# Forward pass of a four-layer transformer with attention and feed-forward blocks

A Trainium2 kernel in Tile, and a series of changes to it. Each change is traced through the code, then its result is given.

The kernel emits a chain of layers in which projections run on TensorE as three products of high and low float32r halves (`mm3`), accumulated in PSUM. In `layer0`, `group_attn` takes one query tile of 128 tokens and four heads at a time: `scores` and `softmax` produce `p`, `transpose_p` moves it through the `pt` banks, and `pair_mm` accumulates the product with the values in `pv`. Python generators such as `project1`, `project_u` and `mod_quad` are advanced between attention steps, so that projection and modulation work is placed among them in the code. PSUM is handed out by tag, with one spare bank `x` that `spare[0]` lends to a tag. Dependencies and slot waits are derived from the order in which the code writes and reads each tile.

## The inputs

The reference program's inputs, by name, type and shape:

~~~text
x: float32 [1, 512, 1024]
c: float32 [1, 1024]
ctx: float32 [1, 256, 1024]
c_ctx: float32 [1024]
w_mod: float32 [2, 1024, 6144]
b_mod: float32 [2, 6144]
g_pre_mix: float32 [2, 1024]
g_post_mix: float32 [2, 1024]
g_pre_ffn: float32 [2, 1024]
g_post_ffn: float32 [2, 1024]
we_in: float32 [1, 1024, 1280]
we_out: float32 [1, 1024, 1024]
we_q_gain: float32 [1, 64]
we_k_gain: float32 [1, 64]
we_pool: float32 [1, 4, 128, 128]
we_pool_scale: float32 [1, 512]
wo_in: float32 [1, 1024, 1536]
wo_out: float32 [1, 1024, 1024]
wo_sink: float32 [1, 16]
w_ffn_in: float32 [2, 1024, 5632]
w_ffn_out: float32 [2, 2816, 1024]
norm_mix_2: float32 [2, 1024]
norm_ffn_2: float32 [2, 1024]
norm_final_2: float32 [1024]
ev_w_in_2: float32 [1, 1024, 3048]
ev_kv_gain_2: float32 [1, 128]
ev_w_uk_2: float32 [1, 8, 64, 128]
ev_w_uv_2: float32 [1, 8, 128, 64]
ev_lambda_2: float32 [1, 4, 64]
ev_subln_2: float32 [1, 128]
ev_w_out_2: float32 [1, 1024, 1024]
od_w_in_2: float32 [1, 1024, 2608]
od_cmp_pe_2: float32 [1, 2, 32, 64]
od_cmp_w1_2: float32 [1, 2, 2048, 128]
od_cmp_w2_2: float32 [1, 2, 128, 64]
od_w_out_2: float32 [1, 1024, 1024]
ffn_w_gate_2: float32 [2, 1024, 2816]
ffn_w_up_2: float32 [2, 1024, 2816]
ffn_w_down_2: float32 [2, 2816, 1024]
~~~

## The kernel

This version passes the check below. Parts that the changes do not touch are left out, as marked.

~~~python
import math
import numpy as np
import concourse.bass as bass
import concourse.tile as tile
from concourse import mybir
F32 = mybir.dt.float32
F32R = mybir.dt.float32r
BF16 = mybir.dt.bfloat16
I32 = mybir.dt.int32
AF = mybir.ActivationFunctionType
OP = mybir.AluOpType
AX = mybir.AxisListType
D = 1024
KT = 8
NF = 22
FPARTS = ((0, 8), (8, 16), (16, 22))
NEG = -1.0e30
EPS = 1e-6
def _rope_tables(pos, dim):
    inv = np.float32(10000.0) ** (-np.arange(0, dim, 2, dtype=np.float32) / np.float32(dim))
    ang = pos.astype(np.float32)[:, None] * inv[None, :].astype(np.float32)
    return np.cos(ang).astype(np.float32), np.sin(ang).astype(np.float32)
def _tok(t):
    return np.ascontiguousarray(t.reshape(4, 128, -1).transpose(1, 0, 2))
# ... lines 25 to 65 left out
def _chunk(w, cols, ktr=4):
    w = w[:, cols] if not isinstance(cols, slice) else w[:, cols]
    n = w.shape[1]
    k = w.shape[0] // 128 // ktr
    return np.ascontiguousarray(w.reshape(k, ktr, 128, n).transpose(0, 2, 1, 3)).reshape(k, 128, ktr * n)
def _r(a, n):
    return np.arange(a, a + n)
def _cols(v):
    return np.ascontiguousarray(v.reshape(-1, 128).T)
def _ffn_layout(gate, up, down):
    g = gate.reshape(8, 128, NF, 128)
    u = up.reshape(8, 128, NF, 128)
    wi = np.stack([g, u], 3).transpose(2, 1, 0, 3, 4)
    wi = np.ascontiguousarray(wi).reshape(NF, 128, 2048)
    d = down.reshape(NF, 128, 2, 512).transpose(2, 1, 0, 3)
    return wi, np.ascontiguousarray(d)
def layout(i):
# ... lines 83 to 106 left out
    o["qk_gain"] = np.concatenate([np.tile(i["we_q_gain"][0], 4), i["we_k_gain"][0]])[None, :]
# ... lines 108 to 159 left out
    def __init__(self, tiles):
        self.tiles = tiles
    def __getitem__(self, at):
        p, k, tok = at
        if isinstance(k, slice):
            i = k.start // 4
            return self.tiles[i][p, k.start - 4 * i:k.stop - 4 * i, tok]
        return self.tiles[k // 4][p, k % 4, tok]
def emit(tc, a, out, layers=(0, 1, 2, 3), dbg=None):
    nc = tc.nc
    P = 128
    V, S, G, T = nc.vector, nc.scalar, nc.gpsimd, nc.tensor
    opened = []
    def open_pool(name, side=None):
        kw = {} if side is None else {"side": side}
        m = tc.tile_pool(name=name, bufs=1, reuse_waits="tile", **kw)
        p = m.__enter__()
        opened.append(m)
        return m, p
    def close(m):
        opened.remove(m)
        m.__exit__(None, None, None)
    mps = tc.tile_pool(name="psum", bufs=1, space=bass.MemoryType.PSUM)
# ... lines 183 to 187 left out
    _, hp = open_pool("hp")
    turn = {"mm": 0, "s": 0, "pt": 0, "pv": 0}
    spare = ["mm"]
    banks = {"mm": 1, "s": 3, "pt": 2, "pv": 1}
    def bank(tag):
        k = tag
        if spare[0] == tag:
            turn[tag] += 1
            if turn[tag] % (banks[tag] + 1) == 0:
                k = "x"
        return ps.tile([P, 512], F32, tag=k, name=tag, bufs=banks.get(k, 1))
    def mm_tile():
        return bank("mm")
    def s_tile():
        return bank("s")
    def pt_tile():
        return bank("pt")
    def pv_tile():
        return bank("pv")
    def raw_tile():
        return wp.tile([P, 2048], F32, tag="raw", name="raw", bufs=2)
    def big():
        return wp.tile([P, D], F32, tag="big", name="big", bufs=2)
    def scratch(n):
        return wp.tile([P, D], BF16, tag="scr", name="scr", bufs=1)[:, :n]
    def t2(tag="t2", bufs=3):
        return wp.tile([P, 512], F32, tag=tag, name=tag, bufs=bufs)
    def col(n=1, tag="c", bufs=6, dt=F32):
        return sm.tile([P, 8], dt, tag=tag, name=tag, bufs=bufs)[:, :n]
    narrow = col
    def ts(tt, w=128):
        return slice(tt * w, tt * w + w)
    ident = cst.tile([P, P], F32, name="ident")
    nc.sync.dma_start(ident, a["ident"])
    identb = cst.tile([P, P], BF16, name="identb")
    V.tensor_copy(identb, ident)
    maskb = cst.tile([P, 2, P], BF16, name="maskb")
    UP, LO = maskb[:, 0, :], maskb[:, 1, :]
# ... lines 226 to 228 left out
    def copy(dst, src, scale=None):
        S.activation(dst, src, AF.Copy, **({} if scale is None else {"scale": scale}))
    def sub(dst, x, y):
        V.tensor_tensor(dst, x, y, OP.subtract)
    def split(hi, lo, src):
        copy(hi, src)
        sub(lo, src, hi)
    def rstd(ss, n, mult=1.0, eps=EPS):
        w = ss.shape[-1]
        def col(w, tag, bufs=6):
            if w <= 8:
                return narrow(w, tag, bufs)
            return sm.tile([P, 16], F32, tag=tag + "w", name=tag, bufs=1 + (tag == "nz"))[:, :w]
# ... lines 242 to 256 left out
    def unit(src, k, c, p=None, bufs=4):
        n = k * c
        p = wp if p is None else p
        hi = p.tile([P, 1024], F32R, tag="wh", name="wh", bufs=bufs)[:, :n].rearrange("p (k c) -> p k c", k=k)
        lo = p.tile([P, 1024], F32R, tag="wl", name="wl", bufs=bufs)[:, :n].rearrange("p (k c) -> p k c", k=k)
        split(hi, lo, src)
        return hi, lo
# ... lines 264 to 274 left out
    def mm3(o, x, w, start, stop):
        T.matmul(o, x[0], w[0], start=start, stop=False)
        T.matmul(o, x[0], w[1], start=False, stop=False)
        T.matmul(o, x[1], w[0], start=False, stop=stop)
    def gemm_tok(o, h, tok, w):
        n = len(w)
        for kt in range(n):
            mm3(o, (h[0][:, kt, tok], h[1][:, kt, tok]), w[kt], kt == 0, kt == n - 1)
    def issue(mms, first=True, last=True):
        for k, (o, l, r) in enumerate(mms):
            T.matmul(o, l, r, start=first and k == 0, stop=last and k == len(mms) - 1, skip_group_check=True)
    def square_sum(x, n):
        ss = col()
        S.activation(scratch(n), x, AF.Square, accum_out=ss)
        return ss
    def to_h(xn, h, tok, evac):
        for half in range(2):
            pt = pt_tile()
            for j in range(4):
                T.transpose(pt[:, ts(j)], xn[:, ts(4 * half + j)], ident)
            evac(pt, slice(4 * half, 4 * half + 4))
    def prenorm(xt, h, tok, grow):
        r = rstd(square_sum(xt, D), D)
        xn = big()
        V.scalar_tensor_tensor(xn, xt, r, grow, op0=OP.mult, op1=OP.mult)
        def evac(pt, k):
            split(h[0][:, k, tok], h[1][:, k, tok], pt.rearrange("p (a b) -> p a b", a=4))
        to_h(xn, h, tok, evac)
# ... lines 303 to 315 left out
    def g_row(name, k, p):
        g = p.tile([P, D], F32, tag="grow", name="grow", bufs=1)
        nc.sync.dma_start(g, a[name][k:k + 1].to_broadcast([P, D]))
        return g
    def new_h(p=None, n=512):
        p = hp if p is None else p
        return tuple(p.tile([P, KT, n], F32R, tag=f"h{x}", name=f"h{x}") for x in "hl")
    def out_last(l, hid, f0, fp, put, after):
        nk = len(hid)
        ws = []
        for half in range(2):
            w = []
            for k0 in range(0, nk, 4):
# ... lines 329 to 333 left out
                for u in range(0, m, 2):
                    if half and k0 + u == nk - 2:
                        for j in range(2):
                            p = tuple(fp.tile([P, 512], F32R, tag=f"h{x}", name=f"h{x}", bufs=8) for x in "hl")
# ... lines 338 to 352 left out
    def ffn(l, h, ntt, fp, put, pump=lambda: None, after=None):
        n = ntt * 128
        for part, (f0, f1) in enumerate(FPARTS):
            hid = []
            for f in range(f0, f1):
# ... lines 358 to 371 left out
                t = fp.tile([P, n], F32, tag="t", name="t", bufs=3)
# ... lines 373 to 375 left out
                hh, hl = (fp.tile([P, n], F32R, tag=f"h{x}", name=f"h{x}", bufs=8) for x in "hl")
# ... lines 377 to 408 left out
    TILES = [(tt, half) for tt in range(4) for half in range(2)]
    def out_proj(names, otf, steps, op, put, both=True):
        w, last, o2 = {}, None, {}
        def parts(step):
# ... lines 413 to 417 left out
            o2[tt] = tuple(op.tile([P, KT, P], F32R, tag=f"o{x}", name="o", bufs=2) for x in "hl")
# ... lines 419 to 442 left out
        def v3(t):
            return t.rearrange("p (h d) -> p h d", h=nh)
        def v5(t):
            return t.rearrange("p (h s r q) -> p h s r q", h=nh, s=sub2, r=2)
# ... lines 447 to 452 left out
    def dup(x, n):
        d = t2("dup", 2)[:, :128 * n]
        G.tensor_scalar(d.rearrange("p (n a w) -> p n a w", n=n, a=2),
                        x.rearrange("p (n w) -> p n w", n=n)[:, :, None, :].to_broadcast([P, n, 2, 64]),
                        1.0, None, op0=OP.mult)
        return d
    def q_stacks(pt, qs, nq, tok, scale=0.125):
        v = pt.rearrange("p (j t) -> p j t", t=P)[:, 0:nq // 2, :]
        for b in range(2):
            q, o = slice(64 * b, 64 * b + 64), slice(64 - 64 * b, 128 - 64 * b)
            copy(qs[q, b::2, tok], v[q], scale)
            V.scalar_tensor_tensor(qs[o, b::2, tok], v[q], scale, qs[q, b::2, tok], op0=OP.mult, op1=OP.subtract)
# ... lines 465 to 474 left out
    def runs(bl):
        i = 0
        while i < len(bl):
            j = i + 1
            while j < len(bl) and bl[j][0] is bl[i][0] and bl[j][2] == bl[j - 1][2] + 128:
                j += 1
            yield i, j
            i = j
    def scores(qs, h, q0, blocks):
        res = []
        cuts = [0, len(blocks)]
        if len(blocks) > 4:
            cuts.insert(1, min(4, next(runs(blocks))[1]))
        for b0, b1 in zip(cuts, cuts[1:]):
            bl = blocks[b0:b1]
# ... lines 490 to 502 left out
    def softmax(banks, pp, pmax, pbufs, sink=None, gate=None, norm=True):
# ... lines 504 to 511 left out
        p = pp.tile([P, 128 * pmax], F32, tag="p", name="p", bufs=pbufs)
# ... lines 513 to 535 left out
    def transpose_p(p, nblk, dst):
        for b0 in range(0, nblk, 4):
            n = min(4, nblk - b0)
            pt = pt_tile()
            for j in range(n):
                T.transpose(pt[:, ts(j)], p[:, ts(b0 + j)], ident)
            copy(dst[:, b0:b0 + n, :], pt[:, :n * 128].rearrange("p (b q) -> p b q", b=n))
    def pair_mm(pv, v, pt, first, last):
        for b in range(2):
            T.matmul(pv[64 * b:64 * b + 64, :], v, pt[:, b, :], start=first, stop=last, skip_group_check=True)
    def group_attn(qs, q0, branches, pp, nbmax, dst, pre=None, pbufs=4, ptbufs=3):
        pv = pv_tile()[:, :256]
        for pair in range(2):
            o = pv[:, ts(pair)]
            first = True
            if pre is not None:
                pair_mm(o, pre[0], pre[1][:, 2 * pair:2 * pair + 2, :], True, False)
                first = False
            for bi, br in enumerate(branches):
                nblk = len(br["blocks"])
                pt = pp.tile([P, nbmax, 2, P], F32, tag="pt", name="pt", bufs=ptbufs)[:, :nblk]
                for s in range(2):
                    h = 2 * pair + s
                    banks = scores(qs, h, q0, br["blocks"])
                    p, _, _ = softmax(banks, pp, nbmax, pbufs, br["sink"](h) if "sink" in br else None,
                                   br["gate"](h) if "gate" in br else None)
                    transpose_p(p, nblk, pt[:, :, s, :])
                for b, blk in enumerate(br["blocks"]):
                    pair_mm(o, blk[4], pt[:, b], first, bi == len(branches) - 1 and b == nblk - 1)
                    first = False
        copy(dst, pv.rearrange("p (a q) -> p a q", a=2))
    def rope_table(p, name, hd):
        t = p.tile([P, 2, 4, hd], F32, name=name)
        nc.sync.dma_start(t, a[name])
        return t
    def causal(ks, kl, v, qt, diag=UP):
        return [(ks, kl, 128 * kt, diag if kt == qt else None, v(kt)) for kt in range(qt + 1)]
    def layer3(x, h):
        m3, p3 = open_pool("l3")
        otf = p3.tile([P, KT, 512], F32, name="otf")
        m3b, p3 = open_pool("l3b")
        gates = p3.tile([P, 4, 48], F32, name="gates")
        tab = rope_table(p3, "rope64", 64)
        ksc = p3.tile([P, 4, 32], F32R, name="ksc")
        klc = p3.tile([P, 4, 32], F32R, name="klc")
        vc = p3.tile([32, 4, 64], F32, name="vc")
        cmask = p3.tile([P, 4, 32], BF16, name="cmask")
        cvalid = p3.tile([P, 4, 1], F32, name="cvalid")
        nc.sync.dma_start(cvalid, a["cmp_valid"])
        mc, pc = open_pool("l3c")
        cm = pc.tile([P, 4, 32], F32, name="cm")
        nc.sync.dma_start(cm, a["cmp_mask"])
        V.tensor_copy(cmask, cm)
        pe = pc.tile([P, 2, 16], F32, name="pe")
        nc.sync.dma_start(pe, a["cmp_pe"])
        w2 = pc.tile([P, 3, 64], F32, name="w2")
        nc.sync.dma_start(w2, a["cmp_w2"])
        for kv in range(2):
            tp = pc.tile([P, 4, 512], F32, name=f"tp{kv}")
# ... lines 595 to 630 left out
            y = pc.tile([P, 4, 32], F32, name=f"y{kv}")
# ... lines 632 to 642 left out
        close(mc)
        spare[0] = "pt"
        mg, pg = open_pool("l3g")
        def project(g):
            qs = pg.tile([P, 4, 512], F32R, tag="qs", name="qs", bufs=2)
            ks = pg.tile([P, 2, 512], F32R, tag="ks", name="ks", bufs=2)
            kl = pg.tile([P, 2, 512], F32R, tag="kl", name="kl", bufs=2)
            vt = pg.tile([P, 4, 2, 64], F32, tag="vt", name="vt", bufs=2)
            yield qs, [(ks[:, b, :], kl[:, b, :]) for b in range(2)], vt
            w = chunk(f"l3_in{g}", 512)
            for tt in range(4):
# ... lines 654 to 659 left out
                yield
        nxt = project(0)
        ops = next(nxt)
        for _ in nxt:
            pass
        for g in range(4):
            qs, kb, vt = ops
            if g < 3:
                nxt = project(g + 1)
                ops = next(nxt)
            for qt in range(4):
                gt = gates[:, qt, 12 * g:12 * g + 12]
# ... lines 672 to 693 left out
                pch = pg.tile([32, 4, P], F32, tag="pc", name="pc", bufs=2)
# ... lines 695 to 697 left out
                group_attn(qs, ts(qt).start, brs, pg, 4, otf[:, 2 * g:2 * g + 2, ts(qt)], (vc[:, g, :], pch))
                next(nxt, None)
        spare[0] = "mm"
        close(mg)
        close(m3b)
        return m3, otf
    A_SCALE = 96 ** -0.5
    def layer2(x, h):
        m2, p2 = open_pool("l2")
        otfb = p2.tile([P, 4, 512], F32, name="otfb")
        def otfa(dt, p=p2):
            return p.tile([P, 4, 512], dt, tag="otfa", name="otfa", bufs=1)
# ... lines 710 to 712 left out
        selm = p2.tile([P, 3, 512], BF16, name="selm")
        accs = [p2.tile([P, 128 * qt + 128], F32, name=f"acc{qt}") for qt in range(1, 4)]
        iw = p2.tile([P, 4, 8], F32, name="iw")
        krs = p2.tile([96, 512], F32R, name="krs")
        vk = p2.tile([P, 4, P], F32, name="vk")
        kvg = p2.tile([P, P], F32, name="kvg")
        sln = p2.tile([P, P], F32, name="sln")
        lam, nlam, sc, c0, sc2 = (p2.tile([P, 1], F32, name=f"lam{k}") for k in range(5))
        ck = p2.tile([P, 2, 512], F32R, name="ck")
# ... lines 722 to 740 left out
        iqs = [pd.tile([P, 2, 512], F32R, tag=t, name="iqs", bufs=2) for t in ("qs", "ks", "kl", "pt")]
        ik = pd.tile([P, 2, 512], F32R, tag="pt", name="ik", bufs=2)
        iks, ikl = ik[:, 0, :], ik[:, 1, :]
        def project(hd):
            qs = pd.tile([P, 2, 512], F32R, tag="qs", name="qs", bufs=2)
            ks = pd.tile([P, 2, 512], F32R, tag="ks", name="ks", bufs=2)
            kl = pd.tile([P, 2, 512], F32R, tag="kl", name="kl", bufs=2)
            vt = pd.tile([P, 4, P], F32, tag="vt", name="vt", bufs=2)
# ... lines 749 to 798 left out
        for tt in range(4):
# ... lines 800 to 806 left out
            for j in range(4):
                q_stacks(pt[:, ts(j)], iqs[j], 2, ts(tt))
        nxt = project(0)
        ops = next(nxt)
        for qt in range(1, 4):
            n = 128 * qt + 128
            acc = accs[qt - 1][:, :n]
            for hh in range(8):
                (o, _, _), = scores(iqs[hh // 2], hh % 2, 128 * qt, causal(iks, ikl, lambda kt: None, qt, None))
                r = pd.tile([P, 512], F32, tag="p", name="p", bufs=5)[:, :n]
# ... lines 817 to 821 left out
                if hh == 7 or (qt == 2 and hh == 3):
                    next(nxt)
            V.tensor_tensor(acc[:, ts(qt)], acc[:, ts(qt)], UP, OP.add)
        def top():
# ... lines 826 to 847 left out
        def pairs(g, tags, n=P):
            return [pd.tile([P, 2, 512], F32R, tag=t, name=t, bufs=2)[0:n] for t in tags]
        def project_q(g):
# ... lines 851 to 857 left out
            for tt in range(4):
# ... lines 859 to 880 left out
                if g == 1:
                    next(topk, None)
                yield
        for _ in nxt:
            pass
        done = None
        for hd in range(4):
            qs, kb, vt = ops
            if hd < 3:
                nxt = project(hd + 1)
                ops = next(nxt)
            else:
                nxt = project_q(0)
            ys = pd.tile([P, 512], F32, tag="ys", name="ys", bufs=2)
            ss = col(4, "ss", 16)
            for qt in range(4):
# ... lines 897 to 904 left out
                V.scalar_tensor_tensor(p0[:, :n], p1[:, :n], w1, p0[:, :n], op0=OP.mult, op1=OP.subtract)
                next(nxt, None)
                pt = pd.tile([P, 4, 2, P], F32, tag="pt", name="pt", bufs=2)[:, :, 0, :]
                transpose_p(p0, qt + 1, pt)
# ... lines 909 to 912 left out
                for _ in range(2):
                    next(topk, None)
                if qt == 1 and done:
                    finish(*done)
            done = hd, ys, ss
        for _ in project_q(1):
            pass
        finish(*done)
        raw = raw_tile()[:, :1024].rearrange("p (h c) -> p h c", h=8)
# ... lines 922 to 935 left out
        for q2 in range(2):
            for g in range(2):
                ol = [pd.tile([P, 2, 512], F32R, tag="qs", name="ol", bufs=2).rearrange("p a (b c) -> p (a b) c", b=2)
                      for c in "hl"]
                for qt in (2 * q2, 2 * q2 + 1):
                    n = 128 * qt + 128
                    pv = pv_tile()
                    for pair in range(2):
                        pt = pd.tile([P, 4, 2, P], F32, tag="pt", name="pt", bufs=2)[:, :qt + 1]
                        for s in range(2):
# ... lines 946 to 956 left out
                            transpose_p(p, qt + 1, pt[:, :, s, :])
                            next(topk, None)
                        issue([(pv[:, ts(pair, 256)], vk[:, b, :], pt[:, b]) for b in range(qt + 1)])
                    split(ol[0][:, :, ts(qt % 2)], ol[1][:, :, ts(qt % 2)], pv.rearrange("p (h q) -> p h q", h=4))
                for pair in range(2):
# ... lines 962 to 964 left out
                    copy(otf[:, 2 * g + pair, ts(q2, 256)], o)
        spare[0] = "mm"
        close(md)
        close(m2b)
        return m2, (otf, otfb)
    def add_half(x):
        def put(tt, half, o):
            V.tensor_tensor(x[tt][:, ts(half, 512)], x[tt][:, ts(half, 512)], o, OP.add)
        return put
# ... lines 974 to 978 left out
        def put(tt, half, o):
            add(tt, half, o)
            return (lambda: prenorm(x[tt], h, ts(tt), gr)) if half else None
# ... lines 982 to 987 left out
    def load_mods():
        cs = md.tile([P, KT, 32], F32, name="cs")
# ... lines 990 to 996 left out
        gpre = md.tile([P, 4, KT], F32, name="gpre")
        nc.sync.dma_start(gpre, a["g_pre"])
        modc = [md.tile([P, 6, KT, 2], F32, name=f"modc{l}") for l in range(2)]
        gcols = [md.tile([P, 2, 2, KT], F32, name=f"gcol{l}") for l in range(2)]
        return cs, gpre, modc, gcols
    def mod_quad(l, q, acc, hold=8, pace=1, slot=raw_tile):
        cs, gpre, modc, gcols = mods
        row = t2() if q == 0 else md.tile([P, 512], F32, tag="row", name="row", bufs=2)
        nc.sync.dma_start(row, a["b_mod"][l, q])
        for k in range(8):
            raw = slot()
            nc.sync.dma_start(raw, a["w_mod"][l, ts(k), ts(q, 2048)])
            if k % hold == 0:
                o = acc()
            for j in range(4):
                T.matmul(o[32 * j:32 * j + 32, :], cs[:, k, :], raw[:, ts(j, 512)], start=k % hold == 0,
                         stop=k % hold == hold - 1, skip_group_check=True)
            if k % hold == hold - 1:
                V.tensor_tensor(row, row, o, OP.add)
            if k % pace == pace - 1 and k < 7:
                yield
        pt = pt_tile()
        for j in range(4):
            T.transpose(pt[:, ts(j)], row[:, ts(j)], ident)
        V.tensor_copy(modc[l][:, 2 * q:2 * q + 2, :, :].rearrange("p v (j b) w -> p (v j) b w", j=2),
                      pt.rearrange("p (b j w) -> p j b w", b=4, j=4)[:, :, :, 0:2])
        if q > 0:
            rows[l, q] = row
        if q != 1:
            k = q // 2
            for who in range(2):
                V.scalar_tensor_tensor(gcols[l][:, k, who, :], modc[l][:, 1 if k == 0 else 4, :, who], 1.0,
                                       gpre[:, 2 * k + l, :], op0=OP.add, op1=OP.mult)
        yield
    def gate_rows(l, k, who, p, bufs=2):
# ... lines 1032 to 1037 left out
        gg = p.tile([P, D], F32, tag="gg", name="gg", bufs=bufs)
# ... lines 1039 to 1044 left out
    def mod_cols(l, k, who):
        return mods[3][l][:, k, who, :], mods[2][l][:, 3 * k, :, who]
    def post_half(y, o, ss, gg, half, add=False):
        d = y[:, ts(half, 512)]
        if add:
            V.tensor_tensor(d, d, o, OP.add)
            o = d
        S.activation(scratch(512), o, AF.Square, accum_out=ss[half])
        V.tensor_tensor(d, o, gg[:, ts(half, 512)], OP.mult)
    def post(x, y, ss, xin=None):
        s2 = col()
        V.tensor_tensor(s2, ss[0], ss[1], OP.add)
        V.scalar_tensor_tensor(x, y, rstd(s2, D), x if xin is None else xin, op0=OP.mult, op1=OP.add)
    def ffn_block1(l, h, x, fp, who, pump=lambda: None, after=None):
        y, gg = [], []
        ss = [[col(1, "ss", 16) for _ in range(2)] for _ in x]
        def put(tt, half, part, o):
            if not y:
                y.extend(fp.tile([P, D], F32, tag="y", name="y", bufs=len(x)) for _ in x)
# ... lines 1064 to 1071 left out
                if half == 1:
                    post(x[tt], y[tt], ss[tt])
        ffn(l, h, len(x), fp, put, pump, after)
    def layer0(after):
        h = new_h()
        m0, p0 = open_pool("l0")
        otfa = p0.tile([P, 4, 768], F32, name="otfa")
        mh, ph = open_pool("l0h")
        hc = new_h(ph, 256)
        qkg = ph.tile([P, 320], F32, name="qkg")
        psc = ph.tile([P, 4], F32, name="psc")
        tab = ph.tile([P, 2, 4, 64], F32, name="tab")
        mx, px = open_pool("l0x")
        xT = px.tile([P, KT, 768], F32, name="xT")
        raws = [px.tile([P, 1536], F32, name=f"raw{i}") for i in range(2)]
        bcol = px.tile([P, 2, KT], F32, name="bcol")
        cs, gpre, modc, gcols = mods
        HH = ((h, 0, 512), (hc, 512, 256))
        def load_x(tt):
            xt = big() if tt < 2 else px.tile([P, D], F32, name=f"xin{tt}")
            nc.sync.dma_start(xt, a["x"][ts(tt)] if tt < 4 else a["ctx"][ts(tt - 4)])
            return xt
        def norm_x(tt, xt, r):
            V.tensor_scalar(xt, xt, r, None, op0=OP.mult)
            for half in range(2):
                pt = pt_tile()
                for j in range(4):
                    T.transpose(pt[:, ts(j)], xt[:, ts(4 * half + j)], ident)
                (copy if half else V.tensor_copy)(xT[:, 4 * half:4 * half + 4, ts(tt)], pt.rearrange("p (a b) -> p a b", a=4))
        def load_mod(kt):
            raw = raw_tile() if kt % 3 else px.tile([P, 2048], F32, tag="mr", name="mr", bufs=1)
            nc.sync.dma_start(raw, a["w_mod0"][kt])
            return raw.rearrange("p (k c) -> p k c", k=8)
        def modulate(kt, raw):
            o = pt_tile()
            for i in range(2):
                for j in range(4):
                    T.matmul(o[32 * j:32 * j + 32, :256], cs[:, 2 * j + i, :], raw[:, 2 * j + i, :], start=i == 0,
                             stop=i == 1, skip_group_check=True)
            row = t2()[:, :256]
            V.tensor_copy(row, o[:, :256])
            pt = pt_tile()
            for v in range(2):
                T.transpose(pt[:, ts(v)], row[:, ts(v)], ident)
            m = col(4, "m4").rearrange("p (v w) -> p v w", v=2)
            V.tensor_reduce(m, pt[:, :256].rearrange("p (v j w) -> p v w j", v=2, j=4)[:, :, 0:2, :], AX.X, OP.add)
            V.tensor_tensor(modc[0][:, 0:2, kt, :], m, bcol[:, :, kt:kt + 1].to_broadcast([P, 2, 2]), OP.add)
            V.scalar_tensor_tensor(gcols[0][:, 0, :, kt], modc[0][:, 1, kt, :], 1.0,
                                   gpre[:, 0, kt:kt + 1].to_broadcast([P, 2]), op0=OP.add, op1=OP.mult)
        def operands(kt):
            for who, (hh, t0, n) in enumerate(HH):
                t = xT[:, kt, t0:t0 + n]
                V.tensor_scalar(t, t, gcols[0][:, 0, who, kt:kt + 1], modc[0][:, 0, kt, who:who + 1], op0=OP.mult,
                                op1=OP.add)
                split(hh[0][:, kt, :], hh[1][:, kt, :], t)
        def group():
            qs = pa.tile([P, 4, 768], F32R, tag="qs", name="qs", bufs=2)
            ks = pa.tile([P, 1, 768], F32R, tag="ks", name="ks", bufs=2)
            kl = pa.tile([P, 1, 768], F32R, tag="kl", name="kl", bufs=2)
            vt = pa.tile([P, 6, 64], F32, tag="vt", name="vt", bufs=2)
            return qs, ks, kl, vt
        def head_sums(o, ss):
            sq = big()[:, :320]
            S.activation(sq, o[:, :320], AF.Square)
            V.tensor_reduce(ss, sq.rearrange("p (h d) -> p h d", h=5), AX.X, OP.add)
        def heads(tt, r, ops):
            qs, ks, kl, vt = ops
            if tt < 4:
                r2 = t2()[:, :320]
                rope(r2, r, 5, 64, tab[:, :, tt, :], 2)
                r = r2
            qk_stacks(r, 1, qs, ks, kl, ts(tt))
        def head_norm(v, n):
            sq = big()[:, :n * 320].rearrange("p (h d) -> p h d", d=64)
            S.activation(sq, v, AF.Square)
            ss = col(5, "m4") if n == 1 else sm.tile([P, 16], F32, tag="ssw", name="ssw", bufs=1)[:, :5 * n]
            V.tensor_reduce(ss, sq, AX.X, OP.add)
            rs = rstd(ss, 64)
            V.tensor_tensor(v, v, rs[:, :, None].to_broadcast([P, 5 * n, 64]), OP.mult)
            v = v.rearrange("p (t h) d -> p t (h d)", t=n)
            G.tensor_tensor(v, v, qkg[:, None, :].to_broadcast([P, n, 320]), OP.mult)
        def project1():
            ops = group()
            yield ops
            w = chunk("l0_in1", 384)
            for tt in range(6):
                o = mm_tile()
                gemm_tok(o[:, :384], h if tt < 4 else hc, ts(tt % 4), w)
                copy(ops[3][:, tt, :], o[:, 320:384])
                r = pa.tile([P, 320], F32, tag="pj", name="pj", bufs=2)
                copy(r, o[:, :320])
                head_norm(r.rearrange("p (h d) -> p h d", d=64), 1)
                heads(tt, r, ops)
                yield
        def project_u():
            t = pa.tile([P, 4, 768], F32R, tag="qs", name="u", bufs=2).bitcast(F32)
            u.append(t.rearrange("p a b -> p (a b)").rearrange("p (t c) -> p t c", t=6))
            w = chunk("l0_in2", 512)
            for tt in range(6):
                o = mm_tile()
                gemm_tok(o, h if tt < 4 else hc, ts(tt % 4), w)
                copy(u[0][:, tt, :], o)
                yield
        raw, w0 = {0: load_mod(0)}, []
        xs = [load_x(tt) for tt in range(6)]
        nc.sync.dma_start(bcol, a["b_mod0"])
        def load_w(i):
            nc.sync.dma_start(raws[i], a["l0_in0"][i])
            v = raws[i].rearrange("p (k c) -> p k c", k=4)
            for n in range(2):
                hi, lo = unit(v[:, 2 * n:2 * n + 2, :], 2, 384)
                w0.extend((hi[:, k, :], lo[:, k, :]) for k in range(2))
        modulate(0, raw.pop(0))
        for t0 in range(0, 6, 2):
            s2 = col(2)
            for k in range(2):
                S.activation(scratch(D), xs[t0 + k], AF.Square, accum_out=s2[:, k:k + 1])
            rr = rstd(s2, D)
            for k in range(2):
                norm_x(t0 + k, xs[t0 + k], rr[:, k:k + 1])
        load_w(0)
        raw[1] = load_mod(1)
        raw[2] = load_mod(2)
        load_w(1)
        accs = [f() for f in (mm_tile, mm_tile, s_tile, s_tile, s_tile, pv_tile)]
        for kt in range(KT):
            if kt:
                modulate(kt, raw.pop(kt))
            operands(kt)
            if kt < 5:
                raw[kt + 3] = load_mod(kt + 3)
            for tt in range(6):
                hh = h if tt < 4 else hc
                mm3(accs[tt][:, :384], (hh[0][:, kt, ts(tt % 4)], hh[1][:, kt, ts(tt % 4)]), w0[kt], kt == 0, kt == 7)
        nc.sync.dma_start(tab, a["rope_ax"])
        nc.sync.dma_start(qkg, a["qk_gain"].to_broadcast([P, 320]))
        nc.sync.dma_start(psc, a["we_pool_scale"])
        close(mx)
        ma, pa = open_pool("l0a", "right")
        ops = [group()]
        for t0 in (0, 3):
            r = pa.tile([P, 6, 2, P], F32, tag="pt", name="pj", bufs=2).rearrange("p a b c -> p (a b c)")[:, :960]
            for tt in range(3):
                copy(ops[0][3][:, t0 + tt, :], accs[t0 + tt][:, 320:384])
                copy(r[:, ts(tt, 320)], accs[t0 + tt][:, :320])
            head_norm(r.rearrange("p (h d) -> p h d", d=64), 3)
            for tt in range(3):
                heads(t0 + tt, r[:, ts(tt, 320)], ops[0])
        u = []
        nxt = project1()
        ops.append(next(nxt))
        fill = (s for t in (nxt, project_u()) for s in t)
        more = (s for q in (1, 2) for s in mod_quad(0, q, mm_tile, 2, 2))
        for g in range(2):
            qs, ks, kl, vt = ops[g]
            k0, k1 = ks[:, 0, :], kl[:, 0, :]
            for qt in range(6):
                blocks = [(k0, k1, 128 * kt, None, vt[:, kt, :]) for kt in range(0 if qt < 4 else 4, 6)]
                group_attn(qs, 128 * qt, [dict(blocks=blocks)], pa, 6, otfa[:, 2 * g:2 * g + 2, ts(qt)], pbufs=3,
                           ptbufs=2)
                next(fill, None)
                next(more, None)
        for t in (fill, more):
            for _ in t:
                pass
        otfb = [t.rearrange("p k t -> p (k t)")[:, :1536].bitcast(F32).rearrange("p (k t) -> p k t", k=2)
                for t in new_h(ph, 256)]
        raw = raw_tile()[:, :512].rearrange("p (k c) -> p k c", k=4)
        nc.sync.dma_start(raw, a["we_pool"])
        wph, wpl = unit(raw, 4, 128)
        for g in range(4):
            pm = pa.tile([P, 6, 2, P], F32, tag="pt", name="pm", bufs=2).rearrange("p a b c -> p (a b c)")[:, :896]
            nc.sync.dma_start(pm, a["pool_m"][:, g, :])
            for f0, n, plan in ((0, 512, ((0, 0, 0, 256), (1, 256, 0, 384), (2, 256, 128, 384), (3, 640, 256, 256))),
                                (512, 256, ((4, 0, 0, 256), (5, 640, 0, 256)))):
                o = mm_tile()
                issue([(o[:, t:t + w], u[0][:, st, ts(g)], pm[:, m:m + w]) for st, m, t, w in plan])
                dh, dl = (pa.tile([P, 1, 768], F32R, tag=x, name="d", bufs=2)[:, 0, :n] for x in ("ks", "kl"))
                split(dh, dl, o[:, :n])
                y = s_tile()
                issue([(y[:, :n], wph[:, g, :], dh), (y[:, :n], wph[:, g, :], dl), (y[:, :n], wpl[:, g, :], dh)])
                copy(otfb[g // 2][:, g % 2, f0:f0 + n], y[:, :n], psc[:, g:g + 1])
        close(ma)
        x, xc, mxc = open_x()
        mhc, m0h = open_pool("hc", "right")
        hc = new_h(m0h, 256)
        h = new_h()
        mo, po = open_pool("op")
        gg = [gate_rows(0, 0, who, po) for who in range(2)]
        ss = {}
        def put(tt, half, o):
            xt = (x + xc)[tt]
            if half == 0:
                ss[tt] = [col(1, "ss", 16) for _ in range(2)]
            post_half(xt, o, ss[tt], gg[tt // 4], half)
            def then():
                xin = big()
                nc.sync.dma_start(xin, a["x"][ts(tt)] if tt < 4 else a["ctx"][ts(tt - 4)])
                post(xt, xt, ss[tt], xin)
                prenorm_mod(xt, h if tt < 4 else hc, ts(tt % 4), *mod_cols(0, 1, tt // 4))
            return then if half else None
        order = [(tt, 0) for tt in range(6)] + [(tt, 1) for tt in (4, 5, 0, 1, 2, 3)]
        out_proj(("l0_out0", "l0_out1"), (otfa, *otfb), order, po, put, False)
        close(mo)
        close(mh)
        close(m0)
        mf, fp = open_pool("ffnc")
        more = 1 in layers
        first = mod_quad(1, 0, pv_tile, slot=lambda p=fp: p.tile([P, 2048], F32, tag="mr", name="mr", bufs=2))
        turns = [0]
        def pump():
            turns[0] += 1
            if more and turns[0] % 2:
                next(first, None)
        ffn_block1(0, hc, xc, fp, 1, pump)
        close(mf)
        close(mhc)
        mf, fp = open_pool("ffn")
        ctx, steps = None, iter(())
        if more:
            ctx, step = context(xc, mxc, fp)
            steps = (s for q in (1, 2) for s in mod_quad(1, q, pv_tile))
        turns2 = [0]
        def pump2():
            turns2[0] += 1
            if more and turns2[0] == 2:
                step()
            elif turns2[0] > 2:
                next(steps, None)
        ffn_block1(0, h, x, fp, 0, pump2, after(x, fp))
        close(mf)
        return x, ctx
    def context(xc, mxc, p):
        hc = [Halves([p.tile([P, 4, 256], F32R, tag="y", name="hc", bufs=4) for _ in range(2)]) for _ in range(2)]
        for tt in range(2):
            prenorm_mod(xc[tt], hc, ts(tt), *mod_cols(1, 0, 1))
        close(mxc)
        mk, pk = open_pool("l1k", "right")
        kcs, kcl = (pk.tile([P, 4, 256], F32R, name=f"kc{c}") for c in "sl")
        vcx = pk.tile([P, 2, 4, 64], F32, name="vcx")
        def step():
            w = chunk("l1_kv", 512)
            for tt in range(2):
                o = mm_tile()
                gemm_tok(o, hc, ts(tt), w)
                copy(vcx[:, tt], o[:, 256:512].rearrange("p (g d) -> p g d", g=4))
                r = t2()[:, :256]
                copy(r, o[:, :256])
                kk = dup(r, 4)
                pt = pt_tile()
                for j in range(4):
                    T.transpose(pt[:, ts(j)], kk[:, ts(j)], ident)
                split(kcs[:, :, ts(tt)], kcl[:, :, ts(tt)], pt.rearrange("p (j t) -> p j t", j=4))
        return (mk, kcs, kcl, vcx), step
    def layer1(x, ctx, h, after):
        mk, kcs, kcl, vcx = ctx
        m1, p1 = open_pool("l1")
        otf = p1.tile([P, KT, 512], F32, name="otf")
        m1b, p1 = open_pool("l1b")
        tab = rope_table(p1, "rope_ax", 64)
        sk = p1.tile([P, 2, 16], F32, name="sk")
        nc.sync.dma_start(sk[:, 0, :], a["sink"].to_broadcast([P, 16]))
        V.tensor_scalar(sk[:, 1, :], sk[:, 0, :], -1.0, None, op0=OP.mult)
        spare[0] = "s"
        mg, pg = open_pool("l1g")
        def project(g):
            qs = pg.tile([P, 4, 512], F32R, tag="qs", name="qs", bufs=2)
            ks = pg.tile([P, 1, 512], F32R, tag="ks", name="ks", bufs=2)
            kl = pg.tile([P, 1, 512], F32R, tag="kl", name="kl", bufs=2)
            vt = pg.tile([P, 4, 64], F32, tag="vt", name="vt", bufs=2)
            yield qs, ks, kl, vt
            w = chunk(f"l1_in{g}", 384)
            for tt in range(4):
                o = mm_tile()
                gemm_tok(o[:, :384], h, ts(tt), w)
                copy(vt[:, tt, :], o[:, 320:384])
                r = t2()[:, :320]
                rope(r, o[:, :320], 5, 64, tab[:, :, tt, :], 2)
                qk_stacks(r, 1, qs, ks, kl, ts(tt))
                yield
        nxt = project(0)
        ops = next(nxt)
        for _ in nxt:
            pass
        for g in range(4):
            qs, ks, kl, vt = ops
            if g < 3:
                nxt = project(g + 1)
                ops = next(nxt)
            k0, k1, c0, c1 = ks[:, 0, :], kl[:, 0, :], kcs[:, g, :], kcl[:, g, :]
            for qt in range(4):
                blocks = [(k0, k1, 128 * kt, (LO, None, UP)[kt - qt + 1], vt[:, kt, :])
                          for kt in range(max(qt - 1, 0), min(qt + 2, 4))]
                blocks += [(c0, c1, 128 * t, None, vcx[:, t, g, :]) for t in range(2)]
                def sink(hh, g=g):
                    k = 4 * g + hh
                    return sk[:, 0, k:k + 1], sk[:, 1, k:k + 1]
                group_attn(qs, 128 * qt, [dict(blocks=blocks, sink=sink)], pg, 5, otf[:, 2 * g:2 * g + 2, ts(qt)],
                           pbufs=3)
                next(nxt, None)
        spare[0] = "mm"
        close(mg)
        close(m1b)
        close(mk)
        mo, po = open_pool("op")
        gg = gate_rows(1, 0, 0, po, 1)
        y = [po.tile([P, D], F32, tag="y", name="y", bufs=2) for tt in range(4)]
        ss = {}
        h = new_h()
        def put(tt, half, o):
            if half == 0:
                ss[tt] = [col(1, "ss", 16) for _ in range(2)]
            post_half(y[tt], o, ss[tt], gg, half)
            def then():
                post(x[tt], y[tt], ss[tt])
                prenorm_mod(x[tt], h, ts(tt), *mod_cols(1, 1, 0))
            return then if half else None
# ... lines 1389 to 1394 left out
    def open_x():
        _, xp = open_pool("xp", "right")
        x = [xp.tile([P, D], F32, name=f"x{tt}") for tt in range(4)]
        if layers[0] > 1:
            return x, None, None
        mxc, xp = open_pool("xc", "right")
        return x, [xp.tile([P, D], F32, name=f"xc{tt}") for tt in range(2)], mxc
    rows = {}
    mm, md = None, None
    if layers[0] < 2:
        mm, md = open_pool("md")
        mods = load_mods()
    ready = {}
# ... lines 1408 to 1411 left out
                def final(tt):
                    r = rstd(square_sum(x[tt], D), D)
                    V.scalar_tensor_tensor(x[tt], x[tt], r, gf, op0=OP.mult, op1=OP.mult)
                    nc.sync.dma_start(out[ts(tt)], x[tt])
# ... lines 1416 to 1419 left out
            def norm(tt):
                if tt == 0:
                    ready[l] = new_h()
                if l == 1:
                    prenorm_mod(x[tt], ready[l], ts(tt), *mod_cols(1, 0, 0))
                else:
                    prenorm(x[tt], ready[l], ts(tt), gr)
# ... lines 1427 to 1430 left out
    else:
# ... lines 1432 to 1434 left out
        if xc is not None:
            for tt in range(2):
                nc.sync.dma_start(xc[tt], a["ctx"][ts(tt)])
            for q in range(3):
                for _ in mod_quad(1, q, mm_tile):
                    pass
            mc, pc = open_pool("l1c")
            ctx, step = context(xc, mxc, pc)
# ... lines 1443 to 1449 left out
    if 1 in layers:
        layer1(x, ctx, ready[1], front(2))
    if mm is not None:
        close(mm)
    if 2 in layers:
        m, otf = layer2(x, ready[2])
# ... lines 1456 to 1461 left out
def kernel(**inputs):
# ... lines 1463 to 1466 left out
    aps = {n: nc.dram_tensor(f"in_{n}_dram", v.shape, mybir.dt.from_np(v.dtype), kind="ExternalInput").ap()
           for n, v in arrays.items()}
    out = nc.dram_tensor("out_0_dram", (512, D), F32, kind="ExternalOutput").ap()
# ... lines 1470 to 1474 left out
~~~

## The check

Each version is built for the chip and then run in the instruction-level simulator with its race detector on. The run must end, and the outputs must be finite and agree with the reference within bounds. A version can fail by a data race (a PSUM bank conflict among them), a semaphore race, a deadlock, NaN or inf, wrong values, a read of memory that it has not written, or a refusal by the build. The simulator fills memory that was never written with NaN and refuses most reads of bytes that still belong to an earlier tile. Tile gives a tile its slot at its first write; tiles of one tag take their slots in the order in which the code first writes them, while other ready work may be reordered; a deadlock over slots is found when the kernel is built.

## Change 1, to the kernel above

~~~diff
--- before.py
+++ after.py
@@ -1220,20 +1220,26 @@
         u = []
         nxt = project1()
         ops.append(next(nxt))
-        fill = (s for t in (nxt, project_u()) for s in t)
+        for _ in nxt:
+            pass
+        fill = project_u()
         more = (s for q in (1, 2) for s in mod_quad(0, q, mm_tile, 2, 2))
         for g in range(2):
+            if g:
+                spare[0] = "s"
             qs, ks, kl, vt = ops[g]
             k0, k1 = ks[:, 0, :], kl[:, 0, :]
             for qt in range(6):
                 blocks = [(k0, k1, 128 * kt, None, vt[:, kt, :]) for kt in range(0 if qt < 4 else 4, 6)]
                 group_attn(qs, 128 * qt, [dict(blocks=blocks)], pa, 6, otfa[:, 2 * g:2 * g + 2, ts(qt)], pbufs=3,
                            ptbufs=2)
-                next(fill, None)
+                if g:
+                    next(fill, None)
                 next(more, None)
         for t in (fill, more):
             for _ in t:
                 pass
+        spare[0] = "mm"
         otfb = [t.rearrange("p k t -> p (k t)")[:, :1536].bitcast(F32).rearrange("p (k t) -> p k t", k=2)
                 for t in new_h(ph, 256)]
         raw = raw_tile()[:, :512].rearrange("p (k c) -> p k c", k=4)
~~~

The change runs `project1` to its end before the attention loop, advances `project_u` only while `g` is 1, and moves the spare bank to tag `s` for that group. Two things are to be checked: whether `u` takes its `qs` slot only after the last read of `ops[0]`'s `qs`, and whether every tile in bank `x` is released before the next tag's tile there is written.

Tag `qs` of pool `l0a` has `bufs=2`, and its first two tiles are those of `ops[0]` and `ops[1]`; `u` is the third. `project_u` first writes `u` in `copy(u[0][:, tt, :], o)`, and `if g:` puts that step behind group 1's `group_attn` for `qt` 0. The attention reads of `ops[0]`'s `qs` are six `qt` times four heads, all in group 0. The slot wait of `u` therefore rests only on earlier code. Six calls in group 1 meet the six yields of `project_u`, and `ops[1]` is complete before the loop.

`x` is a tag with one buffer, from `bufs=banks.get(k, 1)`. In group 0 only `mm_tile` reaches it, and each `mod_quad` step emits `V.tensor_tensor(row, row, o, OP.add)` before it yields. In group 1 every fourth `s_tile` reaches it; after `softmax` returns, `group_attn` names only `p`. `project_u` and `mod_quad` then share bank `mm`, each reading its tile before its yield. Every reader in `x` precedes the next writer and needs no tile first written after that writer, so both handovers of `spare[0]` complete.

Verdict: it passes the check.

Result: the version passed the check.

## Change 2, on top of change 1

~~~diff
--- before.py
+++ after.py
@@ -1225,8 +1225,6 @@
         fill = project_u()
         more = (s for q in (1, 2) for s in mod_quad(0, q, mm_tile, 2, 2))
         for g in range(2):
-            if g:
-                spare[0] = "s"
             qs, ks, kl, vt = ops[g]
             k0, k1 = ks[:, 0, :], kl[:, 0, :]
             for qt in range(6):
@@ -1239,7 +1237,6 @@
         for t in (fill, more):
             for _ in t:
                 pass
-        spare[0] = "mm"
         otfb = [t.rearrange("p k t -> p (k t)")[:, :1536].bitcast(F32).rearrange("p (k t) -> p k t", k=2)
                 for t in new_h(ph, 256)]
         raw = raw_tile()[:, :512].rearrange("p (k c) -> p k c", k=4)
~~~

The change removes both assignments to `spare[0]`, so that tag `mm` keeps the spare bank through both attention groups and the drain. Two things are to be checked: whether the `s` tiles that `scores` and `softmax` hold at once fit in the three `s` banks, and whether the `mm_tile` uses of `project_u` and `mod_quad` are each released before their bank is written again.

With `spare = ["mm"]` left alone in `layer0`, `bank("s")` returns tag `s` there, which has three banks. `blocks` has six entries for `qt` 0 to 3, which `cuts` splits at four into two pieces, and two entries for `qt` 4 and 5, which stay one piece. A head thus needs two banks at most, and once `softmax` has returned, `group_attn` reads only `p`. Three banks cover the two, with one left for the next head.

Consecutive `mm_tile` calls alternate between `mm` and `x`. `mod_quad`, with `hold` and `pace` both 2, takes one tile per step and adds it to `row` before it yields; its eight steps end at `qt` 1 of group 1. `project_u` takes one tile per step and copies it to `u[0]` before it yields.

That copy also needs a `qs` slot. It stands in group 1, after every read of `ops[0]`'s `qs`, and group 0's own `mm_tile` users never touch `u`. The slot comes free, the copy runs, and the bank is released.

Verdict: it passes the check.

Result: the version passed the check.

## Change 3, to the kernel above

~~~diff
--- before.py
+++ after.py
@@ -1229,11 +1229,13 @@
                 blocks = [(k0, k1, 128 * kt, None, vt[:, kt, :]) for kt in range(0 if qt < 4 else 4, 6)]
                 group_attn(qs, 128 * qt, [dict(blocks=blocks)], pa, 6, otfa[:, 2 * g:2 * g + 2, ts(qt)], pbufs=3,
                            ptbufs=2)
-                next(fill, None)
+                if g:
+                    next(fill, None)
                 next(more, None)
         for t in (fill, more):
             for _ in t:
                 pass
+        spare[0] = "mm"
         otfb = [t.rearrange("p k t -> p (k t)")[:, :1536].bitcast(F32).rearrange("p (k t) -> p k t", k=2)
                 for t in new_h(ph, 256)]
         raw = raw_tile()[:, :512].rearrange("p (k c) -> p k c", k=4)
~~~

The change advances `fill` only in the second attention group and sets `spare[0]` to `mm` after the drain. Two things are to be checked: whether `project1` has written all of `ops[1]`'s `qs`, `ks`, `kl` and `vt` before `group_attn` of group 1 reads them, and whether `u` is first written only after all reads of the tile whose `qs` slot it takes.

`ops.append(next(nxt))` runs `project1` only to `yield ops`, so `ops[1]` exists with nothing written. The six token tiles are written by the next six steps, through `heads(tt, r, ops)` and `copy(ops[3][:, tt, :], o[:, 320:384])`. Those steps are now taken from `fill` only under `if g:`, which is false for all six `qt` of group 0. When group 1 begins, zero of six tiles are written. Its `group_attn` for `qt` 0 stands before the `next(fill, None)` of that trip, and its `scores` call reads `qs`, `ks` and `kl` of `ops[1]`. No earlier line writes them, so no dependency can delay the read. It meets bytes of `qs` that an earlier pool left in that memory, which the simulator refuses; a chip would multiply by them.

`u` itself is safe. Group 1's six calls use up the six yields of `project1`, so `project_u` starts in the drain, after every attention read. `spare[0]` already holds `mm`. The unwritten `qs` is the fault.

Verdict: it reads memory that it has not written, or goes out of bounds.

Result: the version read memory that it had not written, or went out of bounds.

~~~text
RuntimeError: Attempt to read data for sbuf tensor qs_821 (id: 131) accessed memory that's potentially conflicting with
  - xT_112 (line 1085, 
~~~

## Change 4, to the kernel above

~~~diff
--- before.py
+++ after.py
@@ -1229,7 +1229,8 @@
                 blocks = [(k0, k1, 128 * kt, None, vt[:, kt, :]) for kt in range(0 if qt < 4 else 4, 6)]
                 group_attn(qs, 128 * qt, [dict(blocks=blocks)], pa, 6, otfa[:, 2 * g:2 * g + 2, ts(qt)], pbufs=3,
                            ptbufs=2)
-                next(fill, None)
+                if qt % 2:
+                    next(fill, None)
                 next(more, None)
         for t in (fill, more):
             for _ in t:
~~~

The change advances `fill` only after odd values of `qt`, three times per group in place of six, and leaves the remaining steps to the drain. Two things are to be checked: whether `u` takes its `qs` slot only after the last read of `ops[0]`'s `qs`, and whether all six token tiles of `ops[1]` are written before group 1's `group_attn` reads them.

`fill` runs `project1` first, with six steps left after `ops.append(next(nxt))`, and only then `project_u`. Odd values of `qt` give three calls in group 0 and three in group 1, exactly those six. `project_u` therefore begins in the drain, and the first write of `u` stands after the attention reads of `ops[0]`'s `qs`, which all lie in group 0. That place holds.

Group 0's three calls write token tiles 0, 1 and 2 of `ops[1]`: columns 0 to 383 of `qs`, `ks` and `kl`. Group 1 at `qt` 0 builds `blocks` with `kt` from 0 to 5, so its keys span columns 0 to 767. The query columns 0 to 127 are written. In `scores`, `cuts` makes the first piece four blocks, columns 0 to 511, and 384 to 511 of `ks` have no write before this line; tile 3 follows only after `qt` 1. Slices 3 to 5 of `vt` are missing too, but `pair_mm` reads them later. The key read of `ks` takes bytes it never wrote, so the version fails there, and a chip would use stale keys.

Verdict: it reads memory that it has not written, or goes out of bounds.

Result: the version read memory that it had not written, or went out of bounds.

~~~text
RuntimeError: Attempt to read data for sbuf tensor ks_822 (id: 132) accessed memory that's potentially conflicting with
  - raw1_114 (line 1086, 
~~~

## Change 5, on top of change 2

~~~diff
--- before.py
+++ after.py
@@ -1231,12 +1231,13 @@
                 blocks = [(k0, k1, 128 * kt, None, vt[:, kt, :]) for kt in range(0 if qt < 4 else 4, 6)]
                 group_attn(qs, 128 * qt, [dict(blocks=blocks)], pa, 6, otfa[:, 2 * g:2 * g + 2, ts(qt)], pbufs=3,
                            ptbufs=2)
-                if g:
+                if qt % 2:
                     next(fill, None)
                 next(more, None)
         for t in (fill, more):
             for _ in t:
                 pass
+        spare[0] = "mm"
         otfb = [t.rearrange("p k t -> p (k t)")[:, :1536].bitcast(F32).rearrange("p (k t) -> p k t", k=2)
                 for t in new_h(ph, 256)]
         raw = raw_tile()[:, :512].rearrange("p (k c) -> p k c", k=4)
~~~

The change advances `project_u` after every odd `qt` of both groups, in place of every `qt` of the second, and sets `spare[0]` to `mm` after the drain. Two things are to be checked: whether all six slices of `u[0]` are written before the pooling matmuls read them, and whether no read of `ops[0]`'s `qs` follows in the code the first write of `u`.

Odd `qt` gives three calls in each group, six in all, matching the six yields of `project_u`. The pooling matmuls stand after the drain, so all six slices of `u[0]` precede them in the code.

The first write of `u` now stands after `qt` 1 of group 0, while `qt` 2 to 5 still read `ops[0]`'s `qs`. Both `qs` slots are held by `ops[0]` and `ops[1]`, so the copy into `u` waits and its PSUM tile stays occupied. `mm_tile` alternates two banks: `mod_quad` takes the other at `qt` 1 and this one at `qt` 2, where it waits. Its `row` stays incomplete, so the `pt_tile` that it transposes `row` into at `qt` 3 is not written.

The `pt` tiles of `qt` 4 come later in that tag's order. Heads 0 to 2 keep the three `p` slots; head 3 has none and keeps its `s` bank. Heads 0 and 1 of `qt` 5 fill the other two. Head 2 gets no bank, its read of `ops[0]`'s `qs` never happens, and the slot that `u` needs is never released.

Verdict: it deadlocks.

Result: the version deadlocked.

~~~text
DeadlockException: Deadlock detected!
Tile row_6601 (needed by I-6602, InstDMACopy from kernel.py::1005) is waiting for a slot of tag 'row' (without tag= or offset=, a tile's tag is its name) of pool 'md' (bufs=2); all of that tag's slots are held by row_1401, row_2054.
Tile t2_3189 (needed by I-3190, InstDMACopy from kernel.py::1036) is waiting for a slot of tag 't2' (without tag= or offset=, a tile's tag is its name) of pool 'wp' (bufs=3); all of that tag's slots are held by t2_3175, t2_3177, t2_3187.
Tile u_1565 (needed by I-1611, InstActivation from kernel.py::230) is waiting for a slot of tag 'qs' of pool 'l0a' (bufs=2); all of that tag's slots are held by qs_659, qs_821.
[cut]
~~~
